# Decoder layer: convolution, differential and cross attention, gated mix, MLP

A Trainium2 kernel in Tile, and a series of changes to it. Each change is traced through the code, then its result is given.

Every weight product goes through `group`, which loads [128, 2, 512] blocks on the sync queue into `raw`, splits them into `whi` on ScalarE and `wlo` on VectorE, and accumulates hi·whi, hi·wlo and lo·whi in two of the four `acc` PSUM banks. Activations are transposed into hi and lo parts held by `Act` objects, whose 8 KiB tiles share 13 slots of tag `unit` with the other large tiles. Normalisation, convolution, attention heads and transposes are generators, advanced by `x_prep`, by `side_step` at most one step per lane and weight block, or drained by `finish` when their result is needed. Tile derives the semaphores from the accesses and gives the slots of a tag in the order in which the code first writes its tiles. `later` adds issue-order edges only.

## The inputs

The reference program's inputs, by name, type and shape:

~~~text
x: float32 [1, 256, 2048]
mem: float32 [1, 256, 2048]
positions: int32 [1, 256]
g_mix: float32 [1, 2048]
w_in: float32 [1, 2048, 12288]
w_dw: float32 [1, 31, 1024]
b_dw: float32 [1, 1024]
g_conv_ln: float32 [1, 1024]
b_conv_ln: float32 [1, 1024]
w_conv_out: float32 [1, 1024, 2048]
lambda_q1: float32 [1, 128]
lambda_k1: float32 [1, 128]
lambda_q2: float32 [1, 128]
lambda_k2: float32 [1, 128]
g_subln: float32 [1, 256]
w_da_out: float32 [1, 1024, 2048]
g_mem: float32 [1, 2048]
w_mem_kv: float32 [1, 2048, 2048]
w_xa_out: float32 [1, 1024, 2048]
w_mix_out: float32 [1, 2048, 2048]
g_mlp: float32 [1, 2048]
w_up: float32 [1, 2048, 8192]
w_down: float32 [1, 8192, 2048]
g_final: float32 [2048]
~~~

## The kernel

This version passes the check below.

~~~python
from contextlib import ExitStack, nullcontext
import numpy as np
import concourse.bass as bass
import concourse.tile as tile
from concourse import mybir
from concourse.masks import make_identity
from concourse._compat import with_exitstack
F32 = mybir.dt.float32
F32R = mybir.dt.float32r
I32 = mybir.dt.int32
U32 = mybir.dt.uint32
AF = mybir.ActivationFunctionType
ALU = mybir.AluOpType
AX = mybir.AxisListType
PSUM = bass.MemoryType.PSUM
P = 128
D = 2048
S = 256
NT = S // P
CH = 1024
TAPS = 31
DH = 128
DFF = 8192
EPS = 1e-6
G = 512
KB = 2
CONV_RATE = 0.6
NORM_RATE = 1.0
WARM = 8
LAMBDA_INIT = 0.8 - 0.6
NEG = -3.0e38
TWO_PI = float(np.nextafter(np.float32(2 * np.pi), np.float32(0)))
def _turn_pieces(n):
    digits = "0.15915494309189533576888376337251436203445964574045644874766734405889679763"
    from fractions import Fraction
    rest = Fraction(digits)
    out = []
    for i in range(n):
        ulp = Fraction(1, 2 ** (14 + 12 * i))
        q = rest // ulp
        out.append(float(q * ulp))
        rest -= q * ulp
    return out
class Act:
    def __init__(self, pool, name, nkt):
        self.name = name
        self.nkt = nkt
        self.pool = pool
        self.hi_u = {}
        self.lo_u = {}
        self.tasks = [None] * nkt
    def _unit(self, d, part, kt):
        u = kt // 8
        if u not in d:
            d[u] = self.pool.tile([P, 8, S], F32R, tag="unit", name=f"{self.name}_{part}{u}")
        return d[u]
    def hi(self, kt, n=1):
        return self._unit(self.hi_u, "hi", kt)[:, kt % 8 : kt % 8 + n, :]
    def lo(self, kt, n=1):
        return self._unit(self.lo_u, "lo", kt)[:, kt % 8 : kt % 8 + n, :]
class Task:
    def __init__(self, gen, rate=1.0):
        self.gen = gen
        self.rate = rate
        self.credit = 0.0
        self.done = False
    def tick(self):
        self.credit += self.rate
        while self.credit > 0.999:
            self.credit -= 1.0
            self.step()
    def step(self):
        if not self.done:
            try:
                next(self.gen)
            except StopIteration:
                self.done = True
    def finish(self):
        while not self.done:
            self.step()
@with_exitstack
def decoder_layer_kernel(
    ctx: ExitStack,
    tc: tile.TileContext,
    x, mem, positions, g_mix, w_in, w_dw, b_dw, g_conv_ln, b_conv_ln, w_conv_out,
    lambda_q1, lambda_k1, lambda_q2, lambda_k2, g_subln, w_da_out,
    g_mem, w_mem_kv, w_xa_out, w_mix_out, g_mlp, w_up, w_down, g_final, inv_freq,
    out,
):
    nc = tc.nc
    x, mem, out = x[0], mem[0], out[0]
    w_in, w_conv_out, w_da_out, w_mem_kv = w_in[0], w_conv_out[0], w_da_out[0], w_mem_kv[0]
    w_xa_out, w_mix_out, w_up, w_down = w_xa_out[0], w_mix_out[0], w_up[0], w_down[0]
    const = ctx.enter_context(tc.tile_pool(name="const", bufs=1))
    units = ctx.enter_context(tc.tile_pool(name="units", bufs=13))
    wpool = ctx.enter_context(tc.tile_pool(name="wpool", bufs=3))
    work = ctx.enter_context(tc.tile_pool(name="work", bufs=2))
    psum = ctx.enter_context(tc.tile_pool(name="psum", bufs=2, space=PSUM))
    mark = [None]
    first_load = []
    lanes = {"t": [], "conv": [], "a0": [], "a1": []}
    def spawn(gen, lane="t", rate=1.0):
        t = Task(gen, rate)
        lanes[lane].append(t)
        return t
    def prune():
        for lane in lanes.values():
            lane[:] = [t for t in lane if not t.done]
    def side_step():
        for lane in lanes.values():
            if lane:
                lane[0].tick()
        prune()
    def later(ins, first):
        tc.add_manual_dep(
            ins.ins, first.ins.name,
            mybir.DependencyInfo(mybir.DependencyClass.NoSync, mybir.DependencyReason.DATA),
            reason="issue order",
        )
    def finish(*tasks):
        for t in tasks:
            if t is not None:
                t.finish()
    ident = const.tile([P, P], F32, name="ident")
    neg_half = const.tile([P, 8], F32, name="neg_half")
    ones = const.tile([P, P], F32, name="ones")
    with tc.high_priority():
        nc.vector.memset(neg_half, -0.5)
        nc.vector.memset(ones, 1.0 / CH)
        make_identity(nc, ident)
        pw = psum.tile([P, P], F32, tag="at", name="pw")
        for _ in range(WARM):
            nc.tensor.matmul(pw, ones, ones, start=True, stop=True)
        warm = const.tile([P, 1], F32, name="warm")
        nc.scalar.activation(warm, neg_half[:, 0:1], AF.Square)
    def transpose(dst, src):
        k = src.shape[0]
        nc.tensor.transpose(dst, src, ident[:k, :k])
    vecs = (("g_mix", g_mix), ("g_mem", g_mem), ("g_mlp", g_mlp), ("b_dw", b_dw),
            ("g_ln", g_conv_ln), ("b_ln", b_conv_ln), ("g_sub", g_subln))
    col = {}
    n_vec = 0
    for nm, ap in vecs:
        col[nm] = n_vec
        n_vec += ap.shape[1] // P
    vec = const.tile([P, n_vec], F32, name="vec")
    rows_a = const.tile([16, P], F32, name="rows_a")
    rows_b = const.tile([n_vec - 16, P], F32, name="rows_b")
    nc.scalar.dma_start(rows_a, g_mix.rearrange("o (c p) -> (o c) p", p=P))
    def columns(rows, c0):
        n = rows.shape[0]
        pv = psum.tile([P, 512], F32, tag="at", name="pv")
        transpose(pv[:, :n], rows)
        nc.vector.tensor_copy(vec[:, c0 : c0 + n], pv[:, :n])
    def vcol(nm, i):
        return vec[:, col[nm] + i : col[nm] + i + 1]
    def rsqrt_of(ss, n, dim, name):
        m = const.tile([P, n], F32, name=name + "_m")
        nc.vector.tensor_scalar(m, ss, 1.0 / dim, EPS, ALU.mult, ALU.add)
        rv = const.tile([P, n], F32, name=name)
        nc.gpsimd.tensor_tensor(rv, m, neg_half[:, :n], op=ALU.pow)
        return rv
    def both(f):
        seen = []
        def g(t, ps):
            seen.append(ps)
            if len(seen) == NT:
                f(seen)
        return g
    def by_tok(a):
        return [a[:, t, :] for t in range(NT)]
    def to_parts(src, dst, kt0, nkt, gname=None):
        for b in range(0, nkt, 2):
            ps = psum.tile([P, 2, S], F32, tag="tr", name="tr")
            for c in range(2):
                for t in range(NT):
                    transpose(ps[:, c, t * P : (t + 1) * P], src[t][:, (b + c) * P : (b + c + 1) * P])
            yield
            k = kt0 + b
            if gname is None:
                nc.scalar.copy(dst.hi(k, 2), ps)
                nc.vector.tensor_tensor(dst.lo(k, 2), ps, dst.hi(k, 2).bitcast(F32), op=ALU.subtract)
            else:
                for c in range(2):
                    g = vcol(gname, k + c)
                    nc.scalar.activation(dst.hi(k + c), ps[:, c : c + 1, :], AF.Copy, scale=g)
                for c in range(2):
                    g = vcol(gname, k + c)
                    nc.vector.scalar_tensor_tensor(
                        dst.lo(k + c), ps[:, c : c + 1, :], g, dst.hi(k + c).bitcast(F32), ALU.mult, ALU.subtract
                    )
            yield
    def block_transpose(src, dst):
        B = 32
        for q in range(P // B):
            for c in range(P // B):
                for t in range(NT):
                    nc.vector.transpose(
                        dst[c * B : (c + 1) * B, :, t * P + q * B : t * P + (q + 1) * B],
                        src[t].rearrange("p (j c k) -> p j c k", c=P // B, k=B)[q * B : (q + 1) * B, :, c, :],
                    )
            yield
    def block_transpose2(src, dst):
        B = 32
        out_v = dst.rearrange("p j (t s) -> p t j s", t=NT)
        in_v = src.rearrange("p t (j c k) -> p t j c k", c=P // B, k=B)
        for q in range(P // B):
            for c in range(P // B):
                nc.vector.transpose(
                    out_v[c * B : (c + 1) * B, :, :, q * B : (q + 1) * B], in_v[q * B : (q + 1) * B, :, :, c, :]
                )
            yield
    def to_parts_dve(src, dst, kt0, gname=None):
        st = work.tile([P, G // P, S], F32, tag="chunk", name="st", bufs=4)
        yield from (block_transpose if isinstance(src, list) else block_transpose2)(src, st)
        for b in range(0, G // P, 2):
            k = kt0 + b
            if gname is None:
                nc.scalar.copy(dst.hi(k, 2), st[:, b : b + 2, :])
                nc.vector.tensor_tensor(dst.lo(k, 2), st[:, b : b + 2, :], dst.hi(k, 2).bitcast(F32), op=ALU.subtract)
            else:
                for c in range(2):
                    nc.scalar.activation(
                        dst.hi(k + c), st[:, b + c : b + c + 1, :], AF.Copy, scale=vcol(gname, k + c)
                    )
                for c in range(2):
                    nc.vector.scalar_tensor_tensor(
                        dst.lo(k + c), st[:, b + c : b + c + 1, :], vcol(gname, k + c),
                        dst.hi(k + c).bitcast(F32), ALU.mult, ALU.subtract,
                    )
            yield
    def transpose_plain(src, dst, kt0, nkt):
        for b in range(0, nkt, 2):
            ps = psum.tile([P, 2, S], F32, tag="tr", name="tr")
            for c in range(2):
                for t in range(NT):
                    transpose(ps[:, c, t * P : (t + 1) * P], src[t][:, (b + c) * P : (b + c + 1) * P])
            yield
            nc.scalar.copy(dst[:, kt0 + b : kt0 + b + 2, :], ps)
            yield
    def group(w, r0, c0, act, evac, prep=None, split=0):
        nkt = act.nkt
        nkb = nkt // KB
        ps = [psum.tile([P, G], F32, tag="acc", name=f"acc{t}", bufs=4) for t in range(NT)]
        def products(t, kt, whi, wlo):
            hi, lo = act.hi(kt)[:, 0, :], act.lo(kt)[:, 0, :]
            tt = slice(t * P, (t + 1) * P)
            c = kt % KB
            nc.tensor.matmul(ps[t], hi[:, tt], whi[:, c, :], start=kt == 0, stop=False)
            nc.tensor.matmul(ps[t], hi[:, tt], wlo[:, c, :], start=False, stop=False)
            return nc.tensor.matmul(ps[t], lo[:, tt], whi[:, c, :], start=False, stop=kt == nkt - 1)
        held = []
        for kb in range(nkb):
            k = kb * KB
            if prep is not None:
                prep(k)
            raw = wpool.tile([P, KB, G], F32, tag="raw", name="raw", bufs=5)
            ld = nc.sync.dma_start(
                raw, w[r0 + k * P : r0 + (k + KB) * P, c0 : c0 + G].rearrange("(c p) n -> p c n", p=P)
            )
            if prep is not None and kb < 2:
                later(ld, first_load[kb])
            whi = wpool.tile([P, KB, G], F32R, tag="whi", name="whi", bufs=4)
            wlo = wpool.tile([P, KB, G], F32R, tag="wlo", name="wlo")
            with tc.high_priority():
                nc.scalar.copy(whi, raw)
                nc.vector.tensor_tensor(wlo, raw, whi.bitcast(F32), op=ALU.subtract)
            if kb >= nkb - split:
                held.append((k, whi, wlo))
                continue
            for c in range(KB):
                finish(act.tasks[k + c])
                for t in range(NT):
                    mark[0] = products(t, k + c, whi, wlo)
            side_step()
        for k, _, _ in held:
            finish(*act.tasks[k : k + KB])
        mm = None
        for t in range(NT):
            with tc.issue_after(mm.ins) if mm is not None else nullcontext():
                for k, whi, wlo in held:
                    for c in range(KB):
                        mm = products(t, k + c, whi, wlo)
            evac(t, ps[t])
    def chunk_squares(xin, ssum, c):
        junk = work.tile([P, G], F32, tag="t2k", name="junk", bufs=4)
        for t in range(NT):
            nc.scalar.activation(junk, xin[:, t, :], AF.Square, accum_out=ssum[:, t, c : c + 1])
        yield
    def load_chunk(src, c, cuts):
        xin = work.tile([P, NT, G], F32, tag="chunk", name="xin", bufs=4)
        n = G // cuts
        for i in range(cuts):
            cols = slice(c * G + i * n, c * G + (i + 1) * n)
            first_load.append(
                nc.sync.dma_start(xin[:, :, i * n : (i + 1) * n], src[:, cols].rearrange("(t p) n -> p t n", p=P))
            )
        return xin
    def sum_rsqrt(ssum, dim, name):
        tot = const.tile([P, NT], F32, name=name + "_t")
        nc.vector.tensor_reduce(tot, ssum, AX.X, ALU.add)
        return rsqrt_of(tot, NT, dim, name)
    xT = Act(units, "xT", 16)
    ss_x = const.tile([P, NT, 4], F32, name="ss_x")
    rinv = {}
    x_parts = {}
    x_squares = []
    def x_prep(k):
        c = k // 4
        if k % 4 == 0:
            xin = load_chunk(x, c, 2 if c == 0 else 1)
            if c == 0:
                columns(rows_a, 0)
            x_parts[c] = Task(to_parts(by_tok(xin), xT, c * 4, 4, "g_mix"))
            x_squares.append(spawn(chunk_squares(xin, ss_x, c)))
        for _ in range(2):
            x_parts[c].step()
    cosT = const.tile([P, NT, DH // 2], F32, name="cosT")
    sinT = const.tile([P, NT, DH // 2], F32, name="sinT")
    taps = const.tile([P, TAPS * 8], F32, name="taps")
    lam = const.tile([P, 1], F32, name="lam")
    gsub = const.tile([P, 2], F32, name="gsub")
    def load_vectors():
        for nm, ap in vecs[1:]:
            r = col[nm] - 16
            nc.sync.dma_start(rows_b[r : r + ap.shape[1] // P, :], ap.rearrange("o (c p) -> (o c) p", p=P))
            yield
        yield
        columns(rows_b, 16)
        yield
    def load_taps():
        pw = psum.tile([P, 512], F32, tag="at", name="pw")
        for h in range(2):
            transpose(pw[:, h * 124 : (h + 1) * 124], dwr[:, h, :])
        nc.vector.tensor_copy(taps, pw[:, : TAPS * 8])
        yield
    def tables():
        nc.vector.tensor_tensor(prod, lams[:, 0:2, :], lams[:, 2:4, :], op=ALU.mult)
        dots = work.tile([P, 2], F32, name="dots", bufs=1)
        nc.vector.tensor_reduce(dots, prod, AX.X, ALU.add)
        ex = work.tile([P, 2], F32, name="ex", bufs=1)
        nc.scalar.activation(ex, dots, AF.Exp)
        yield
        nc.vector.tensor_scalar(lam, ex[:, 0:1], ex[:, 1:2], LAMBDA_INIT, ALU.subtract, ALU.add)
        nc.vector.tensor_scalar_mul(gsub, vec[:, col["g_sub"] : col["g_sub"] + 2], 1.0 - LAMBDA_INIT)
        yield
        H2 = DH // 2
        posf = work.tile([P, NT], F32, name="posf", bufs=1)
        nc.vector.tensor_copy(posf, pos_i)
        tmp = work.tile([P, 8, NT, H2], F32, tag="chunk", name="tmp", bufs=4)
        ang, ah, al, turn = (tmp[:, i] for i in range(4))
        frs = [tmp[:, 4], tmp[:, 5]]
        wholes = [tmp[:, 6].bitcast(I32), tmp[:, 7].bitcast(I32)]
        turns = 0
        for t in range(NT):
            nc.vector.tensor_scalar_mul(ang[:, t, :], invf, posf[:, t : t + 1])
        yield
        nc.vector.tensor_scalar(
            ah.bitcast(U32), ang.bitcast(U32), 0xFFFFF000, None, ALU.bitwise_and
        )
        nc.vector.tensor_tensor(al, ang, ah, op=ALU.subtract)
        yield
        first = True
        for part, n in ((al, 4), (ah, 5)):
            for cst in reversed(_turn_pieces(n)):
                whole, fr = wholes[turns % 2], frs[turns % 2]
                turns += 1
                nc.vector.tensor_scalar(whole, part, cst, None, ALU.mult)
                if first:
                    nc.vector.scalar_tensor_tensor(turn, part, cst, whole, ALU.mult, ALU.subtract)
                    first = False
                else:
                    nc.vector.scalar_tensor_tensor(fr, part, cst, whole, ALU.mult, ALU.subtract)
                    nc.vector.tensor_tensor(turn, turn, fr, op=ALU.add)
                yield
        for dst, shift in ((sinT, 0.0), (cosT, 0.25)):
            whole, fr = wholes[turns % 2], frs[turns % 2]
            turns += 1
            nc.vector.tensor_scalar(whole, turn, shift, None, ALU.add)
            nc.vector.scalar_tensor_tensor(fr, turn, shift, whole, ALU.add, ALU.subtract)
            nc.scalar.activation(dst, fr, AF.Sin, scale=TWO_PI)
            yield
    uT = units.tile([P, 8, S], F32, tag="unit", name="uT")
    conv = units.tile([P, 8, S], F32, tag="unit", name="conv")
    cvT = Act(units, "cvT", 8)
    sig = {}
    def evac_b(g):
        def f(ps):
            sig[g] = work.tile([P, NT, G], F32, tag="chunk", bufs=4, name="sig")
            if g == 0:
                finish(*x_squares)
                rinv["x"] = sum_rsqrt(ss_x, D, "rinv_x")
            for t in range(NT):
                nc.scalar.activation(sig[g][:, t, :], ps[t], AF.Sigmoid, scale=rinv["x"][:, t : t + 1])
        return both(f)
    conv_tasks = []
    def conv_half(g):
        u = sig[g]
        yield from transpose_plain(by_tok(u), uT, g * 4, 4)
        cbs = range(g * 4, g * 4 + 4)
        for d in range(TAPS):
            for cb in cbs:
                i = (TAPS - 1 - d) * 8 + cb
                w = taps[:, i : i + 1]
                if d == 0:
                    ins = nc.vector.tensor_scalar(
                        conv[:, cb, :], uT[:, cb, :], w, vcol("b_dw", cb), ALU.mult, ALU.add
                    )
                else:
                    ins = nc.vector.scalar_tensor_tensor(
                        conv[:, cb, d:], uT[:, cb, : S - d], w, conv[:, cb, d:], ALU.mult, ALU.add
                    )
                later(ins, mark[0])
            yield
    def conv_norm():
        finish(*conv_tasks)
        lnt = work.tile([P, 4, S], F32, tag="chunk", name="lnt", bufs=4)
        var, std, rstd, nwt = (lnt[:, i, :] for i in range(4))
        pm = psum.tile([P, S], F32, tag="tr", name="pm")
        for h in range(2):
            hs = slice(h * P, (h + 1) * P)
            nc.vector.tensor_reduce(nwt[:, hs], conv[:, :, hs].rearrange("p c s -> p s c"), AX.X, ALU.add)
            yield
        nc.tensor.matmul(pm, ones, nwt, start=True, stop=True)
        yield
        for cb in range(8):
            nc.vector.tensor_tensor(conv[:, cb, :], conv[:, cb, :], pm, op=ALU.subtract)
            if cb % 4 == 3:
                yield
        for cb in range(8):
            sq = work.tile([P, S], F32, tag="ln", name="sq", bufs=4)
            nc.scalar.activation(sq, conv[:, cb, :], AF.Square)
            if cb == 0:
                first = sq
            else:
                nc.vector.tensor_tensor(nwt, first if cb == 1 else nwt, sq, op=ALU.add)
            if cb % 2:
                yield
        pvar = psum.tile([P, S], F32, tag="tr", name="pvar")
        nc.tensor.matmul(pvar, ones, nwt, start=True, stop=True)
        yield
        nc.vector.tensor_scalar(var, pvar, EPS, None, ALU.add)
        nc.scalar.activation(std, var, AF.Sqrt)
        yield
        nc.vector.reciprocal(rstd, std)
        yield
        nc.vector.tensor_tensor(nwt, rstd, rstd, op=ALU.mult)
        nc.vector.tensor_tensor(nwt, nwt, var, op=ALU.mult)
        nc.vector.tensor_scalar(nwt, nwt, -0.5, 1.5, ALU.mult, ALU.add)
        nc.vector.tensor_tensor(rstd, rstd, nwt, op=ALU.mult)
        yield
        for cb in range(8):
            nc.vector.tensor_tensor(conv[:, cb, :], conv[:, cb, :], rstd, op=ALU.mult)
            if cb % 4 == 3:
                yield
        for cb in range(8):
            g, b = vcol("g_ln", cb), vcol("b_ln", cb)
            sg = work.tile([P, S], F32, tag="ln", name="sg", bufs=4)
            nc.scalar.activation(sg, conv[:, cb, :], AF.Sigmoid, scale=g, bias=b)
            y = work.tile([P, S], F32, tag="ln", name="y", bufs=4)
            nc.scalar.activation(y, conv[:, cb, :], AF.Identity, scale=g, bias=b)
            yield
            nc.vector.tensor_tensor(y, y, sg, op=ALU.mult)
            nc.scalar.copy(cvT.hi(cb)[:, 0, :], y)
            nc.vector.tensor_tensor(cvT.lo(cb)[:, 0, :], y, cvT.hi(cb)[:, 0, :].bitcast(F32), op=ALU.subtract)
            yield
    def evac_a(g):
        def f(ps):
            for t in range(NT):
                nc.vector.scalar_tensor_tensor(
                    sig[g][:, t, :], ps[t], rinv["x"][:, t : t + 1], sig[g][:, t, :], ALU.mult, ALU.mult
                )
            if g == 0:
                finish(t_vec, t_taps)
            conv_tasks.append(spawn(conv_half(g), "conv", CONV_RATE))
        return both(f)
    memT = Act(units, "memT", 16)
    ss_mem = const.tile([P, NT, 4], F32, name="ss_mem")
    def load_mem(c):
        xin = load_chunk(mem, c, 1)
        yield
        yield from to_parts(by_tok(xin), memT, c * 4, 4, "g_mem")
        yield from chunk_squares(xin, ss_mem, c)
        if c == 3:
            rinv["mem"] = sum_rsqrt(ss_mem, D, "rinv_mem")
        yield
    group(w_in, 0, CH, xT, evac_b(0), prep=x_prep)
    invf = const.tile([P, DH // 2], F32, name="invf")
    later(nc.gpsimd.dma_start(invf, inv_freq.partition_broadcast(P)), mark[0])
    pos_i = const.tile([P, NT], I32, name="pos_i")
    later(nc.gpsimd.dma_start(pos_i, positions.rearrange("o (t p) -> p (o t)", p=P)), mark[0])
    scr = work.tile([P, 8, P], F32, tag="chunk", name="scr", bufs=4)
    dwr, lams, prod = scr[:124, 0:2, :], scr[:, 2:6, :], scr[:, 6:8, :]
    later(
        nc.gpsimd.dma_start(dwr, w_dw[0].rearrange("t (c p) -> (t c) p", p=P).rearrange("(h q) p -> q h p", h=2)), mark[0]
    )
    for i, ap in enumerate((lambda_q1, lambda_q2, lambda_k1, lambda_k2)):
        later(nc.gpsimd.dma_start(lams[:, i, :], ap[0].partition_broadcast(P)), mark[0])
    t_vec = spawn(load_vectors())
    t_taps = spawn(load_taps())
    group(w_in, 0, 0, xT, evac_a(0))
    t_mem = [spawn(load_mem(c)) for c in range(4)]
    memT.tasks = [t_mem[kt // 4] for kt in range(16)]
    group(w_in, 0, CH + G, xT, evac_b(1))
    group(w_in, 0, G, xT, evac_a(1))
    t_norm = spawn(conv_norm(), "conv", NORM_RATE)
    cvT.tasks = [t_norm] * 8
    kxT = units.tile([P, 8, S], F32, tag="unit", name="kxT")
    vx = units.tile([P, NT, CH], F32, tag="unit", name="vx")
    def evac_kx(g):
        def f(ps):
            if g == 0:
                finish(*t_mem)
            kx = work.tile([P, NT, G], F32, tag="chunk", bufs=4, name="kx")
            for t in range(NT):
                nc.scalar.activation(kx[:, t, :], ps[t], AF.Copy, scale=rinv["mem"][:, t : t + 1])
            kx_tasks.append(spawn(block_transpose2(kx, kxT[:, g * 4 : g * 4 + 4, :])))
        return both(f)
    def evac_vx(g):
        def f(ps):
            for t in range(NT):
                nc.scalar.activation(vx[:, t, g * G : (g + 1) * G], ps[t], AF.Copy, scale=rinv["mem"][:, t : t + 1])
        return both(f)
    kx_tasks = []
    t_tables = spawn(tables())
    for g in range(2):
        group(w_mem_kv, 0, g * G, memT, evac_kx(g))
    for g in range(2):
        group(w_mem_kv, 0, CH + g * G, memT, evac_vx(g))
    xqT = units.tile([P, 8, S], F32, tag="unit", name="xqT")
    xq_tasks = []
    def evac_xq(g):
        def f(ps):
            xq = work.tile([P, NT, G], F32, tag="chunk", bufs=4, name="xq")
            for t in range(NT):
                nc.scalar.activation(xq[:, t, :], ps[t], AF.Copy, scale=rinv["x"][:, t : t + 1])
            xq_tasks.append(spawn(block_transpose2(xq, xqT[:, g * 4 : g * 4 + 4, :])))
        return both(f)
    for g in range(2):
        group(w_in, 0, 5120 + g * G, xT, evac_xq(g))
    xaT = Act(units, "xaT", 8)
    def cross_head(h):
        ps = psum.tile([P, NT, S], F32, tag="at", name="xs")
        for t in range(NT):
            for db in range(2):
                nc.tensor.matmul(
                    ps[:, t, :], xqT[:, 2 * h + db, t * P : (t + 1) * P], kxT[:, 2 * h + db, :],
                    start=db == 0, stop=db == 1,
                )
        yield
        nm = work.tile([P, NT], F32, tag="nm", name="xnm")
        nc.vector.tensor_reduce(nm, ps, AX.X, ALU.max)
        nc.vector.tensor_scalar_mul(nm, nm, -1.0 / 16)
        yield
        p = work.tile([P, NT, S], F32, tag="t2k", name="xp", bufs=4)
        z = work.tile([P, NT], F32, tag="z", name="xz")
        for t in range(NT):
            nc.scalar.activation(
                p[:, t, :], ps[:, t, :], AF.Exp, bias=nm[:, t : t + 1], scale=1.0 / 16, accum_out=z[:, t : t + 1]
            )
        yield
        rz = work.tile([P, NT], F32, tag="rz", name="xrz")
        nc.vector.reciprocal(rz, z)
        for t in range(NT):
            nc.scalar.activation(p[:, t, :], p[:, t, :], AF.Copy, scale=rz[:, t : t + 1])
        yield
        pt = psum.tile([P, 2, S], F32, tag="at", name="xpt")
        for mb in range(2):
            for t in range(NT):
                transpose(pt[:, mb, t * P : (t + 1) * P], p[:, t, mb * P : (mb + 1) * P])
        yield
        pT = work.tile([P, 2, S], F32, tag="t2k", name="xpT", bufs=4)
        nc.scalar.copy(pT, pt)
        yield
        po = psum.tile([P, 2, S], F32, tag="at", name="xo")
        for db in range(2):
            for mb in range(2):
                c0 = h * 256 + db * P
                nc.tensor.matmul(po[:, db, :], vx[:, mb, c0 : c0 + P], pT[:, mb, :], start=mb == 0, stop=mb == 1)
        yield
        nc.scalar.copy(xaT.hi(2 * h, 2), po)
        nc.vector.tensor_tensor(xaT.lo(2 * h, 2), po, xaT.hi(2 * h, 2).bitcast(F32), op=ALU.subtract)
        yield
    def cross():
        finish(*kx_tasks, *xq_tasks)
        for h in range(4):
            yield from cross_head(h)
    t_cross = spawn(cross(), "a0")
    xaT.tasks = [t_cross] * 8
    qT = units.tile([P, 8, S], F32, tag="unit", name="qT")
    kT = units.tile([P, 8, S], F32, tag="unit", name="kT")
    vda = units.tile([P, NT, CH], F32, tag="unit", name="vda")
    qk_tasks = []
    def evac_rope(dst, g):
        def f(ps):
            finish(t_tables)
            H2 = DH // 2
            rot = work.tile([P, NT, G], F32, tag="chunk", bufs=4, name="rot")
            for t in range(NT):
                sc = rinv["x"][:, t : t + 1]
                cs = cosT[:, t, :].unsqueeze(1).to_broadcast([P, 8, H2])
                sn = sinT[:, t, :].unsqueeze(1).to_broadcast([P, 8, H2])
                pv8 = ps[t].rearrange("p (a d) -> p a d", d=H2)
                ac = work.tile([P, 8, H2], F32, tag="t2k", name="ropec", bufs=4)
                as_ = work.tile([P, 8, H2], F32, tag="t2k", name="ropes", bufs=4)
                nc.vector.scalar_tensor_tensor(ac, pv8, sc, cs, ALU.mult, ALU.mult)
                nc.vector.scalar_tensor_tensor(as_, pv8, sc, sn, ALU.mult, ALU.mult)
                c2 = ac.rearrange("p (m h) d -> p m h d", h=2)
                s2 = as_.rearrange("p (m h) d -> p m h d", h=2)
                o2 = rot[:, t, :].rearrange("p (m h d) -> p m h d", h=2, d=H2)
                nc.vector.tensor_tensor(o2[:, :, 0, :], c2[:, :, 0, :], s2[:, :, 1, :], op=ALU.subtract)
                nc.vector.tensor_tensor(o2[:, :, 1, :], c2[:, :, 1, :], s2[:, :, 0, :], op=ALU.add)
            qk_tasks.append(spawn(transpose_plain(by_tok(rot), dst, g * 4, 4)))
        return both(f)
    def evac_v(g):
        def f(ps):
            for t in range(NT):
                nc.scalar.activation(vda[:, t, g * G : (g + 1) * G], ps[t], AF.Copy, scale=rinv["x"][:, t : t + 1])
        return both(f)
    for g in range(2):
        group(w_in, 0, 2048 + g * G, xT, evac_rope(qT, g))
    for g in range(2):
        group(w_in, 0, 3072 + g * G, xT, evac_rope(kT, g))
    ready_v = []
    daT = Act(units, "daT", 8)
    def diff_head(h):
        s_sb = []
        sall = work.tile([P, 768], F32, name="score", bufs=2)
        for t in range(NT):
            nk = (t + 1) * P
            ps = psum.tile([P, 2, S], F32, tag="at", name="ds")
            for m in range(2):
                nc.tensor.matmul(
                    ps[:, m, :nk], qT[:, 2 * h + m, t * P : (t + 1) * P], kT[:, 2 * h + m, :nk],
                    start=True, stop=True,
                )
            sc = sall[:, 256 * t : 256 * t + 2 * nk].rearrange("p (m k) -> p m k", m=2)
            nc.scalar.activation(sc, ps[:, :, :nk], AF.Copy, scale=float(DH) ** -0.5)
            nc.gpsimd.affine_select(
                sc[:, :, t * P : nk], sc[:, :, t * P : nk], pattern=[[0, 2], [-1, P]],
                compare_op=ALU.is_ge, fill=NEG, base=0, channel_multiplier=1,
            )
            s_sb.append(sc)
            yield
        nms, zs = [], []
        for t in range(NT):
            nm = work.tile([P, 2], F32, tag="nm", name="dnm")
            nc.vector.tensor_reduce(nm, s_sb[t], AX.X, ALU.max, negate=True)
            nms.append(nm)
        yield
        for t in range(NT):
            z = work.tile([P, 2], F32, tag="z", name="dz")
            for m in range(2):
                nc.scalar.activation(
                    s_sb[t][:, m, :], s_sb[t][:, m, :], AF.Exp, bias=nms[t][:, m : m + 1], accum_out=z[:, m : m + 1]
                )
            zs.append(z)
        yield
        for t in range(NT):
            rz = work.tile([P, 2], F32, tag="rz", name="drz")
            nc.vector.reciprocal(rz, zs[t])
            zs[t] = rz
        for t in range(NT):
            nc.vector.tensor_scalar(
                s_sb[t][:, 1, :], s_sb[t][:, 1, :], zs[t][:, 1:2], lam, ALU.mult, ALU.mult
            )
        for t in range(NT):
            nc.vector.scalar_tensor_tensor(
                s_sb[t][:, 0, :], s_sb[t][:, 0, :], zs[t][:, 0:1], s_sb[t][:, 1, :], ALU.mult, ALU.subtract
            )
        yield
        while not ready_v:
            yield
        blocks = [(0, 0), (1, 0), (1, 1)]
        pt = psum.tile([P, 3, P], F32, tag="at", name="dpt")
        for i, (t, kb) in enumerate(blocks):
            transpose(pt[:, i, :], s_sb[t][:, 0, kb * P : (kb + 1) * P])
        yield
        aT = work.tile([P, 3, P], F32, tag="t2k", name="aT", bufs=4)
        nc.scalar.copy(aT, pt)
        yield
        po = psum.tile([P, NT, S], F32, tag="at", name="do")
        for i, (t, kb) in enumerate(blocks):
            nc.tensor.matmul(
                po[:, t, :], aT[:, i, :], vda[:, kb, h * 256 : (h + 1) * 256], start=kb == 0, stop=kb == t
            )
        yield
        ss = work.tile([P, NT], F32, tag="oss", name="oss")
        o = work.tile([P, NT, S], F32, tag="t2k", name="o", bufs=4)
        for t in range(NT):
            nc.scalar.activation(o[:, t, :], po[:, t, :], AF.Square, accum_out=ss[:, t : t + 1])
        ms = work.tile([P, NT], F32, tag="oms", name="oms")
        nc.vector.tensor_scalar(ms, ss, 1.0 / 256, EPS, ALU.mult, ALU.add)
        ro = work.tile([P, NT], F32, tag="oro", name="oro")
        nc.gpsimd.tensor_tensor(ro, ms, neg_half[:, :NT], op=ALU.pow)
        yield
        for t in range(NT):
            nc.scalar.activation(o[:, t, :], po[:, t, :], AF.Copy, scale=ro[:, t : t + 1])
        yield
        pt2 = psum.tile([P, 2, S], F32, tag="at", name="dot")
        for eb in range(2):
            for t in range(NT):
                transpose(pt2[:, eb, t * P : (t + 1) * P], o[:, t, eb * P : (eb + 1) * P])
        yield
        for eb in range(2):
            kt = 2 * h + eb
            nc.scalar.activation(daT.hi(kt)[:, 0, :], pt2[:, eb, :], AF.Copy, scale=gsub[:, eb : eb + 1])
        for eb in range(2):
            kt = 2 * h + eb
            nc.vector.scalar_tensor_tensor(
                daT.lo(kt)[:, 0, :], pt2[:, eb, :], gsub[:, eb : eb + 1], daT.hi(kt)[:, 0, :].bitcast(F32),
                ALU.mult, ALU.subtract,
            )
        yield
    def diff(h):
        finish(*qk_tasks)
        yield from diff_head(h)
    t_diff = [spawn(diff(h), f"a{h % 2}") for h in range(4)]
    daT.tasks = [t_diff[kt // 2] for kt in range(8)]
    for g in range(2):
        group(w_in, 0, 4096 + g * G, xT, evac_v(g))
    ready_v.append(True)
    gates = {}
    def gate_group(i, c):
        def f(ps):
            gates[i, c] = work.tile([P, NT, G], F32, tag="gate", name="gate", bufs=4)
            for t in range(NT):
                nc.scalar.activation(gates[i, c][:, t, :], ps[t], AF.Sigmoid, scale=rinv["x"][:, t : t + 1])
        group(w_in, 0, 6144 + i * D + c * G, xT, both(f))
    mT = Act(units, "mT", 16)
    NC4 = D // G
    def products(c):
        mg = work.tile([P, NT, G], F32, tag="chunk", bufs=4, name="mg")
        for j, (i, w, act) in enumerate(((2, w_xa_out, xaT), (1, w_da_out, daT), (0, w_conv_out, cvT))):
            def f(ps, i=i, j=j):
                for t in range(NT):
                    gt = gates[i, c][:, t, :]
                    if j == 0:
                        nc.vector.tensor_tensor(mg[:, t, :], ps[t], gt, op=ALU.mult)
                    else:
                        nc.vector.tensor_tensor(gt, ps[t], gt, op=ALU.mult)
                for t in range(NT):
                    gt = gates[i, c][:, t, :]
                    if j > 0:
                        nc.vector.tensor_tensor(mg[:, t, :], mg[:, t, :], gt, op=ALU.add)
            group(w, 0, c * G, act, both(f))
        tk = spawn(to_parts_dve(mg, mT, c * 4))
        mT.tasks[c * 4 : c * 4 + 4] = [tk] * 4
    for c in range(NC4):
        for i in range(3):
            gate_group(i, c)
        products(c)
    x1 = [units.tile([P, D], F32, tag="unit", name=f"x1_{t}") for t in range(NT)]
    for t in range(NT):
        later(nc.gpsimd.dma_start(x1[t], x[t * P : (t + 1) * P, :]), mark[0])
    gfin = units.tile([P, D], F32, tag="unit", name="gfin")
    later(nc.gpsimd.dma_start(gfin, g_final.partition_broadcast(P)), mark[0])
    x1T = Act(units, "x1T", 16)
    ss1 = const.tile([P, NT, 4], F32, name="ss1")
    def squares(src, dst, c):
        for t in range(NT):
            junk = work.tile([P, G], F32, tag="t2k", name="junk", bufs=4)
            nc.scalar.activation(junk, src[t][:, c * G : (c + 1) * G], AF.Square, accum_out=dst[:, t, c : c + 1])
    def x1_task(c):
        yield from to_parts_dve([x1[t][:, c * G : (c + 1) * G] for t in range(NT)], x1T, c * 4, "g_mlp")
        squares(x1, ss1, c)
        if c == NC4 - 1:
            rinv["mlp"] = sum_rsqrt(ss1, D, "rinv_mlp")
        yield
    for c in range(NC4):
        def f(ps, c=c):
            for t in range(NT):
                xs = x1[t][:, c * G : (c + 1) * G]
                nc.vector.tensor_tensor(xs, ps[t], xs, op=ALU.add)
            tk = spawn(x1_task(c))
            x1T.tasks[c * 4 : c * 4 + 4] = [tk] * 4
        group(w_mix_out, 0, c * G, mT, both(f))
    ss2 = const.tile([P, NT, 8], F32, name="ss2")
    def final_scale(t):
        tot = const.tile([P, 1], F32, name=f"tot{t}")
        nc.vector.tensor_reduce(tot, ss2[:, t, :], AX.X, ALU.add)
        rv = rsqrt_of(tot, 1, D, f"rinv_fin{t}")
        for c in range(NC4):
            xs = x1[t][:, c * G : (c + 1) * G]
            if c == NC4 - 1:
                nc.vector.scalar_tensor_tensor(xs, xs, rv, gfin[:, c * G : (c + 1) * G], ALU.mult, ALU.mult)
            elif c % 2 == 1:
                nc.scalar.activation(xs, xs, AF.Copy, scale=rv)
            else:
                nc.vector.tensor_scalar_mul(xs, xs, rv)
            nc.sync.dma_start(out[t * P : (t + 1) * P, c * G : (c + 1) * G], xs)
    for j in range(DFF // D):
        uu = Act(units, f"ff{j}", 16)
        for g in range(4):
            def f(ps, g=g, uu=uu):
                ru = work.tile([P, NT, G], F32, tag="chunk", bufs=4, name="ru")
                for t in range(NT):
                    nc.scalar.activation(ru[:, t, :], ps[t], AF.Relu, scale=rinv["mlp"][:, t : t + 1])
                for t in range(NT):
                    nc.scalar.activation(ru[:, t, :], ru[:, t, :], AF.Square)
                tk = spawn(to_parts_dve(ru, uu, g * 4))
                uu.tasks[g * 4 : g * 4 + 4] = [tk] * 4
            group(w_up, 0, j * D + g * G, x1T, both(f))
        for c in range(NC4):
            last = j == DFF // D - 1
            H = G // 2
            def f(t, ps, c=c, last=last):
                xs = x1[t][:, c * G : (c + 1) * G]
                if not last:
                    nc.vector.tensor_tensor(xs, ps, xs, op=ALU.add)
                    return
                for h in range(2):
                    hs = slice(h * H, (h + 1) * H)
                    nc.vector.tensor_tensor(xs[:, hs], ps[:, hs], xs[:, hs], op=ALU.add)
                for h in range(2):
                    hs = slice(h * H, (h + 1) * H)
                    junk = work.tile([P, H], F32, tag="t2k", name="junk", bufs=4)
                    i = 2 * c + h
                    nc.scalar.activation(junk, xs[:, hs], AF.Square, accum_out=ss2[:, t, i : i + 1])
                if c == NC4 - 1:
                    final_scale(t)
                else:
                    nc.vector.tensor_tensor(xs, xs, gfin[:, c * G : (c + 1) * G], op=ALU.mult)
            group(w_down, j * D, c * G, uu, f, split=3 if last and c == NC4 - 1 else 0)
_INS = ["x", "mem", "positions", "g_mix", "w_in", "w_dw", "b_dw", "g_conv_ln", "b_conv_ln", "w_conv_out",
        "lambda_q1", "lambda_k1", "lambda_q2", "lambda_k2", "g_subln", "w_da_out",
        "g_mem", "w_mem_kv", "w_xa_out", "w_mix_out", "g_mlp", "w_up", "w_down", "g_final"]
_OUT = (1, S, D)
def kernel(**inputs):
    import concourse.bacc as _bacc
    from concourse.bass_utils import run_bass_kernel_spmd as _run
    nc = _bacc.Bacc("TRN2", target_bir_lowering=False, num_devices=1)
    arrays, args = {}, []
    values = {n: np.ascontiguousarray(inputs[n]) for n in _INS}
    e = np.arange(0, DH, 2) / DH
    values["inv_freq"] = np.float32(1) / (10000.0 ** e).astype(np.float32)
    for name, a in values.items():
        arrays[f"in_{name}_dram"] = a
        args.append(nc.dram_tensor(f"in_{name}_dram", a.shape, mybir.dt.from_np(a.dtype), kind="ExternalInput").ap())
    args.append(nc.dram_tensor("out_0_dram", _OUT, F32, kind="ExternalOutput").ap())
    with tile.TileContext(nc, schedule_with_timeline_sim=True) as tc:
        decoder_layer_kernel(tc, *args)
    r = _run(nc, [arrays], core_ids=[0])
    return r.results[0]["out_0_dram"]
~~~

## The check

Each version is built for the chip and then run in the instruction-level simulator with its race detector on. The run must end, and the outputs must be finite and agree with the reference within bounds. A version can fail by a data race (a PSUM bank conflict among them), a semaphore race, a deadlock, NaN or inf, wrong values, a read of memory that it has not written, or a refusal by the build. The simulator fills memory that was never written with NaN and refuses most reads of bytes that still belong to an earlier tile. Tile gives a tile its slot at its first write; tiles of one tag take their slots in the order in which the code first writes them, while other ready work may be reordered; a deadlock over slots is found when the kernel is built.

## Change 1, to the kernel above

~~~diff
--- before.py
+++ after.py
@@ -190,29 +190,20 @@
                         dst.lo(k + c), ps[:, c : c + 1, :], g, dst.hi(k + c).bitcast(F32), ALU.mult, ALU.subtract
                     )
             yield
-    def block_transpose(src, dst):
-        B = 32
-        for q in range(P // B):
-            for c in range(P // B):
-                for t in range(NT):
-                    nc.vector.transpose(
-                        dst[c * B : (c + 1) * B, :, t * P + q * B : t * P + (q + 1) * B],
-                        src[t].rearrange("p (j c k) -> p j c k", c=P // B, k=B)[q * B : (q + 1) * B, :, c, :],
-                    )
-            yield
     def block_transpose2(src, dst):
         B = 32
         out_v = dst.rearrange("p j (t s) -> p t j s", t=NT)
         in_v = src.rearrange("p t (j c k) -> p t j c k", c=P // B, k=B)
         for q in range(P // B):
             for c in range(P // B):
-                nc.vector.transpose(
+                ins = nc.vector.transpose(
                     out_v[c * B : (c + 1) * B, :, :, q * B : (q + 1) * B], in_v[q * B : (q + 1) * B, :, :, c, :]
                 )
+                later(ins, mark[0])
             yield
     def to_parts_dve(src, dst, kt0, gname=None):
         st = work.tile([P, G // P, S], F32, tag="chunk", name="st", bufs=4)
-        yield from (block_transpose if isinstance(src, list) else block_transpose2)(src, st)
+        yield from block_transpose2(src, st)
         for b in range(0, G // P, 2):
             k = kt0 + b
             if gname is None:
@@ -750,27 +741,28 @@
         for i in range(3):
             gate_group(i, c)
         products(c)
-    x1 = [units.tile([P, D], F32, tag="unit", name=f"x1_{t}") for t in range(NT)]
-    for t in range(NT):
-        later(nc.gpsimd.dma_start(x1[t], x[t * P : (t + 1) * P, :]), mark[0])
+    x1u = [units.tile([P, 2, NT, G], F32, tag="unit", name=f"x1_{u}") for u in range(NC4 // 2)]
+    x1c = [x1u[c // 2][:, c % 2] for c in range(NC4)]
+    for c in range(NC4):
+        later(
+            nc.gpsimd.dma_start(x1c[c], x[:, c * G : (c + 1) * G].rearrange("(t p) n -> p t n", p=P)), mark[0]
+        )
     gfin = units.tile([P, D], F32, tag="unit", name="gfin")
     later(nc.gpsimd.dma_start(gfin, g_final.partition_broadcast(P)), mark[0])
     x1T = Act(units, "x1T", 16)
     ss1 = const.tile([P, NT, 4], F32, name="ss1")
-    def squares(src, dst, c):
+    def x1_task(c):
+        yield from to_parts_dve(x1c[c], x1T, c * 4, "g_mlp")
         for t in range(NT):
             junk = work.tile([P, G], F32, tag="t2k", name="junk", bufs=4)
-            nc.scalar.activation(junk, src[t][:, c * G : (c + 1) * G], AF.Square, accum_out=dst[:, t, c : c + 1])
-    def x1_task(c):
-        yield from to_parts_dve([x1[t][:, c * G : (c + 1) * G] for t in range(NT)], x1T, c * 4, "g_mlp")
-        squares(x1, ss1, c)
+            nc.scalar.activation(junk, x1c[c][:, t, :], AF.Square, accum_out=ss1[:, t, c : c + 1])
         if c == NC4 - 1:
             rinv["mlp"] = sum_rsqrt(ss1, D, "rinv_mlp")
         yield
     for c in range(NC4):
         def f(ps, c=c):
             for t in range(NT):
-                xs = x1[t][:, c * G : (c + 1) * G]
+                xs = x1c[c][:, t, :]
                 nc.vector.tensor_tensor(xs, ps[t], xs, op=ALU.add)
             tk = spawn(x1_task(c))
             x1T.tasks[c * 4 : c * 4 + 4] = [tk] * 4
@@ -781,7 +773,7 @@
         nc.vector.tensor_reduce(tot, ss2[:, t, :], AX.X, ALU.add)
         rv = rsqrt_of(tot, 1, D, f"rinv_fin{t}")
         for c in range(NC4):
-            xs = x1[t][:, c * G : (c + 1) * G]
+            xs = x1c[c][:, t, :]
             if c == NC4 - 1:
                 nc.vector.scalar_tensor_tensor(xs, xs, rv, gfin[:, c * G : (c + 1) * G], ALU.mult, ALU.mult)
             elif c % 2 == 1:
@@ -805,7 +797,7 @@
             last = j == DFF // D - 1
             H = G // 2
             def f(t, ps, c=c, last=last):
-                xs = x1[t][:, c * G : (c + 1) * G]
+                xs = x1c[c][:, t, :]
                 if not last:
                     nc.vector.tensor_tensor(xs, ps, xs, op=ALU.add)
                     return
~~~

The change stores the residual as column chunks `x1c` inside two `x1u` tiles, drops `block_transpose`, and adds an issue-order edge from `mark[0]` to each transpose in `block_transpose2`. Two things are to be checked: whether every load, update, transpose and store of `x1c` addresses the same tokens and columns, and whether the edges from `mark[0]` form no cycle with data or slot waits.

`x1u` is two [P, 2, NT, G] tiles of 8 KiB, and `x1c[c]` is half c % 2 of tile c // 2. The load's `"(t p) n -> p t n"` puts token t·128+p, column c·512+n, at [p, t, n]. The evacuation adds `ps[t]`, whose rows are the tokens from t·128, into `x1c[c][:, t, :]`, and `final_scale` stores that slice to `out[t * P : (t + 1) * P, c * G : (c + 1) * G]`. `block_transpose2` moves column j·128+c·32+k to partition c·32+k of row j for both `t` at once, the same 32×32 blocks that `block_transpose` wrote one `t` at a time. The four uses agree.

`mark[0]` is the last unheld weight matmul already emitted when a transpose is traced, so each edge points backwards in the code. That matmul reads parts whose writes were emitted before it. Its `acc` slots are freed by evacuations two groups back, and the `chunk` slots those need are freed by work emitted earlier, with any block transposes in it tied to earlier marks. The chain only descends. The `unit` tag has `mT` 4, `x1u` 2, `gfin` and `x1T` 4 there, 11 of 13.

Verdict: it passes the check.

Result: the version passed the check.

## Change 2, on top of change 1

~~~diff
--- before.py
+++ after.py
@@ -27,6 +27,9 @@
 CONV_RATE = 0.6
 NORM_RATE = 1.0
 WARM = 8
+WB = 4
+AHEAD = 3
+HOLD = 1
 LAMBDA_INIT = 0.8 - 0.6
 NEG = -3.0e38
 TWO_PI = float(np.nextafter(np.float32(2 * np.pi), np.float32(0)))
@@ -59,10 +62,10 @@
     def lo(self, kt, n=1):
         return self._unit(self.lo_u, "lo", kt)[:, kt % 8 : kt % 8 + n, :]
 class Task:
-    def __init__(self, gen, rate=1.0):
+    def __init__(self, gen, rate=1.0, hold=0):
         self.gen = gen
         self.rate = rate
-        self.credit = 0.0
+        self.credit = -float(hold) * rate
         self.done = False
     def tick(self):
         self.credit += self.rate
@@ -99,8 +102,8 @@
     mark = [None]
     first_load = []
     lanes = {"t": [], "conv": [], "a0": [], "a1": []}
-    def spawn(gen, lane="t", rate=1.0):
-        t = Task(gen, rate)
+    def spawn(gen, lane="t", rate=1.0, hold=0):
+        t = Task(gen, rate, hold)
         lanes[lane].append(t)
         return t
     def prune():
@@ -199,7 +202,7 @@
                 ins = nc.vector.transpose(
                     out_v[c * B : (c + 1) * B, :, :, q * B : (q + 1) * B], in_v[q * B : (q + 1) * B, :, :, c, :]
                 )
-                later(ins, mark[0])
+                later(ins, lo_mark[0])
             yield
     def to_parts_dve(src, dst, kt0, gname=None):
         st = work.tile([P, G // P, S], F32, tag="chunk", name="st", bufs=4)
@@ -229,6 +232,53 @@
             yield
             nc.scalar.copy(dst[:, kt0 + b : kt0 + b + 2, :], ps)
             yield
+    plan = []
+    def plan_groups():
+        def add(w, c0, rows=D, r0=0):
+            plan.append((w, r0, c0, rows // P // KB))
+        for c0 in (CH, 0, CH + G, G):
+            add(w_in, c0)
+        for g in range(4):
+            add(w_mem_kv, g * G)
+        for c0 in (5120, 2048, 3072, 4096):
+            add(w_in, c0)
+            add(w_in, c0 + G)
+        for c in range(D // G):
+            for i in range(3):
+                add(w_in, 6144 + i * D + c * G)
+            for w in (w_xa_out, w_da_out, w_conv_out):
+                add(w, c * G, CH)
+        for c in range(D // G):
+            add(w_mix_out, c * G)
+        for j in range(DFF // D):
+            for g in range(4):
+                add(w_up, j * D + g * G)
+            for c in range(D // G):
+                add(w_down, c * G, D, j * D)
+    plan_groups()
+    at = [0]
+    stream = ((w, r0, c0, kb) for w, r0, c0, nkb in plan for kb in range(nkb))
+    ready = []
+    lo_mark = [None]
+    def produce(after=None):
+        job = next(stream, None)
+        if job is None:
+            return
+        w, r0, c0, kb = job
+        r = r0 + kb * KB * P
+        raw = wpool.tile([P, KB, G], F32, tag="raw", name="raw", bufs=4)
+        ld = nc.sync.dma_start(raw, w[r : r + KB * P, c0 : c0 + G].rearrange("(c p) n -> p c n", p=P))
+        if after is not None:
+            later(ld, after)
+        whi = wpool.tile([P, KB, G], F32R, tag="whi", name="whi", bufs=WB)
+        wlo = wpool.tile([P, KB, G], F32R, tag="wlo", name="wlo", bufs=WB)
+        with tc.high_priority():
+            nc.scalar.copy(whi, raw)
+            lo_mark[0] = nc.vector.tensor_tensor(wlo, raw, whi.bitcast(F32), op=ALU.subtract)
+        ready.append((whi, wlo))
+    def produce_now():
+        produce()
+        return ready.pop(0)
     def group(w, r0, c0, act, evac, prep=None, split=0):
         nkt = act.nkt
         nkb = nkt // KB
@@ -241,21 +291,19 @@
             nc.tensor.matmul(ps[t], hi[:, tt], wlo[:, c, :], start=False, stop=False)
             return nc.tensor.matmul(ps[t], lo[:, tt], whi[:, c, :], start=False, stop=kt == nkt - 1)
         held = []
+        assert plan[at[0]] == (w, r0, c0, nkb)
+        at[0] += 1
         for kb in range(nkb):
             k = kb * KB
             if prep is not None:
                 prep(k)
-            raw = wpool.tile([P, KB, G], F32, tag="raw", name="raw", bufs=5)
-            ld = nc.sync.dma_start(
-                raw, w[r0 + k * P : r0 + (k + KB) * P, c0 : c0 + G].rearrange("(c p) n -> p c n", p=P)
-            )
-            if prep is not None and kb < 2:
-                later(ld, first_load[kb])
-            whi = wpool.tile([P, KB, G], F32R, tag="whi", name="whi", bufs=4)
-            wlo = wpool.tile([P, KB, G], F32R, tag="wlo", name="wlo")
-            with tc.high_priority():
-                nc.scalar.copy(whi, raw)
-                nc.vector.tensor_tensor(wlo, raw, whi.bitcast(F32), op=ALU.subtract)
+                if kb < 2:
+                    produce(first_load[kb])
+            else:
+                for _ in range(2):
+                    if len(ready) <= AHEAD:
+                        produce()
+            whi, wlo = ready.pop(0) if ready else produce_now()
             if kb >= nkb - split:
                 held.append((k, whi, wlo))
                 continue
@@ -735,7 +783,7 @@
                     if j > 0:
                         nc.vector.tensor_tensor(mg[:, t, :], mg[:, t, :], gt, op=ALU.add)
             group(w, 0, c * G, act, both(f))
-        tk = spawn(to_parts_dve(mg, mT, c * 4))
+        tk = spawn(to_parts_dve(mg, mT, c * 4), hold=HOLD)
         mT.tasks[c * 4 : c * 4 + 4] = [tk] * 4
     for c in range(NC4):
         for i in range(3):
@@ -764,7 +812,7 @@
             for t in range(NT):
                 xs = x1c[c][:, t, :]
                 nc.vector.tensor_tensor(xs, ps[t], xs, op=ALU.add)
-            tk = spawn(x1_task(c))
+            tk = spawn(x1_task(c), hold=HOLD)
             x1T.tasks[c * 4 : c * 4 + 4] = [tk] * 4
         group(w_mix_out, 0, c * G, mT, both(f))
     ss2 = const.tile([P, NT, 8], F32, name="ss2")
@@ -790,7 +838,7 @@
                     nc.scalar.activation(ru[:, t, :], ps[t], AF.Relu, scale=rinv["mlp"][:, t : t + 1])
                 for t in range(NT):
                     nc.scalar.activation(ru[:, t, :], ru[:, t, :], AF.Square)
-                tk = spawn(to_parts_dve(ru, uu, g * 4))
+                tk = spawn(to_parts_dve(ru, uu, g * 4), hold=HOLD)
                 uu.tasks[g * 4 : g * 4 + 4] = [tk] * 4
             group(w_up, 0, j * D + g * G, x1T, both(f))
         for c in range(NC4):
~~~

The change loads and splits weights through a planned `stream` ahead of use, reorders transposes behind `lo_mark[0]`, and delays some tasks by `HOLD`. Two things are to be checked: whether `ready` hands each `group` its own blocks in `plan` order, and whether every `whi` or `wlo` slot taken by `produce` is freed by matmuls that do not wait on work ordered after `lo_mark[0]`.

`plan_groups` lists the `group` calls in call order; the four `g * G` columns of `w_mem_kv` cover both key and value calls because `CH` is 2·G. Its count `rows // P // KB` equals `nkt // KB`: 8 blocks, or 4 for the three `CH`-row weights. `produce` draws from one generator and appends to `ready`; `group` pops exactly one entry per `kb`. With equal counts and one order, each pop is the group's own block.

`whi` and `wlo` have 4 slots. `AHEAD` is 3, so the furthest block made in step n is n+3, and it takes the slot of block n−1. The readers of block n−1 were emitted before step n began. Transposes tied to the subtract of block n+3 are traced after it, so those readers cannot need them; matmuls of block n can, but they free a slot only for block n+4.

With `split=3` blocks 5 to 7 are held, block 7 comes from block 3's slot, and the stream is then empty. `HOLD` costs one tick, and `finish` ignores credit.

Verdict: it passes the check.

Result: the version passed the check.

## Change 3, on top of change 1

~~~diff
--- before.py
+++ after.py
@@ -92,7 +92,7 @@
     w_in, w_conv_out, w_da_out, w_mem_kv = w_in[0], w_conv_out[0], w_da_out[0], w_mem_kv[0]
     w_xa_out, w_mix_out, w_up, w_down = w_xa_out[0], w_mix_out[0], w_up[0], w_down[0]
     const = ctx.enter_context(tc.tile_pool(name="const", bufs=1))
-    units = ctx.enter_context(tc.tile_pool(name="units", bufs=13))
+    units = ctx.enter_context(tc.tile_pool(name="units", bufs=11))
     wpool = ctx.enter_context(tc.tile_pool(name="wpool", bufs=3))
     work = ctx.enter_context(tc.tile_pool(name="work", bufs=2))
     psum = ctx.enter_context(tc.tile_pool(name="psum", bufs=2, space=PSUM))
~~~

The change lowers the `units` pool from 13 slots to 11, with the `x1u` layout and the transpose order edges kept. Two things are to be checked: whether `daT` can get its slots while `xT`, `conv`, `xaT`, `qT`, `kT` and `vda` are held, and whether `mT` can get its slots while `xT`, `cvT`, `xaT` and `daT` still have readers to come.

After the first `conv_half` is spawned, 112 side steps pass up to `ready_v.append(True)`, and heads 0 and 1 need seven more to write `daT`. Two `conv_half` tasks of 36 steps at 0.6 take 120, so `conv_norm` writes `cvT` later. When `daT`'s lo part asks, `xT` 4, `conv`, `xaT` 2, `qT`, `kT`, `vda` and `daT`'s hi part hold all 11 slots.

`qT`, `kT` and `vda` wait for heads 2 and 3, whose `ds` needs an `at` slot; both hold `dot` tiles that the `daT.lo` write must read. `daT`'s hi part stays for `w_da_out`, whose four blocks fill the four `whi` slots awaiting the lo product. Later gate and `w_xa_out` weights, whose products are the last readers of `xT` and `xaT`, queue behind them. `conv` stays for `conv_norm`: three `y` and one `sg` fill the four `ln` slots, and each `y` waits for `cvT`, which queues behind `daT`. The circle is closed.

`mT` is first written after `cvT` and is never reached. Alone it would wait for gate groups that read no `mT`.

Verdict: it deadlocks.

Result: the version deadlocked.

~~~text
DeadlockException: Deadlock detected!
Tile daT_lo0_3557 (needed by I-3558, InstTensorScalarPtr from kernel.py::701) is waiting for a slot of tag 'unit' of pool 'units' (bufs=11); all of that tag's slots are held by conv_101, daT_hi0_3554, kT_2060, qT_2059, vda_2061, xT_hi0_116, xT_hi1_236, xT_lo0_119, xT_lo1_239, xaT_hi0_2270, xaT_lo0_2272.
Tile ds_3609 (needed by I-3610, InstMatmult from kernel.py::624) is waiting for a slot of tag 'at' of pool 'psum' (bufs=2); all of that tag's slots are held by dot_3522, dot_3527.
Tile y_4200 (needed by I-4201, InstActivation from kernel.py::452) is waiting for a slot of tag 'ln' of pool 'work' (bufs=4); all of that tag's slots are held by sg_4198, y_4059, y_4110, y_4153.
[cut]
~~~

## Change 4, on top of change 2

~~~diff
--- before.py
+++ after.py
@@ -279,17 +279,25 @@
     def produce_now():
         produce()
         return ready.pop(0)
-    def group(w, r0, c0, act, evac, prep=None, split=0):
+    def group(w, r0, c0, act, evac, prep=None, split=0, row_tiles=1):
         nkt = act.nkt
         nkb = nkt // KB
-        ps = [psum.tile([P, G], F32, tag="acc", name=f"acc{t}", bufs=4) for t in range(NT)]
+        acc = [
+            [psum.tile([P, G], F32, tag="acc", name=f"acc{t}{q}", bufs=4) for q in range(row_tiles)] for t in range(NT)
+        ]
+        ps = [a if row_tiles > 1 else a[0] for a in acc]
+        nrow = P // row_tiles
         def products(t, kt, whi, wlo):
             hi, lo = act.hi(kt)[:, 0, :], act.lo(kt)[:, 0, :]
             tt = slice(t * P, (t + 1) * P)
             c = kt % KB
-            nc.tensor.matmul(ps[t], hi[:, tt], whi[:, c, :], start=kt == 0, stop=False)
-            nc.tensor.matmul(ps[t], hi[:, tt], wlo[:, c, :], start=False, stop=False)
-            return nc.tensor.matmul(ps[t], lo[:, tt], whi[:, c, :], start=False, stop=kt == nkt - 1)
+            for act_part, w_part, first, last in (
+                (hi, whi, kt == 0, False), (hi, wlo, False, False), (lo, whi, False, kt == nkt - 1)
+            ):
+                for q in range(row_tiles):
+                    rows = slice(q * nrow, (q + 1) * nrow)
+                    mm = nc.tensor.matmul(acc[t][q], act_part[rows, tt], w_part[rows, c, :], start=first, stop=last)
+            return mm
         held = []
         assert plan[at[0]] == (w, r0, c0, nkb)
         at[0] += 1
@@ -772,17 +780,20 @@
         mg = work.tile([P, NT, G], F32, tag="chunk", bufs=4, name="mg")
         for j, (i, w, act) in enumerate(((2, w_xa_out, xaT), (1, w_da_out, daT), (0, w_conv_out, cvT))):
             def f(ps, i=i, j=j):
+                if j == 0:
+                    for t in range(NT):
+                        tmp = work.tile([P, G], F32, tag="t2k", name="sum", bufs=4)
+                        nc.scalar.copy(tmp, ps[t][0])
+                        nc.vector.tensor_tensor(tmp, ps[t][1], tmp, op=ALU.add)
+                        nc.vector.tensor_tensor(mg[:, t, :], tmp, gates[i, c][:, t, :], op=ALU.mult)
+                    return
                 for t in range(NT):
                     gt = gates[i, c][:, t, :]
-                    if j == 0:
-                        nc.vector.tensor_tensor(mg[:, t, :], ps[t], gt, op=ALU.mult)
-                    else:
-                        nc.vector.tensor_tensor(gt, ps[t], gt, op=ALU.mult)
+                    nc.vector.tensor_tensor(gt, ps[t], gt, op=ALU.mult)
                 for t in range(NT):
                     gt = gates[i, c][:, t, :]
-                    if j > 0:
-                        nc.vector.tensor_tensor(mg[:, t, :], mg[:, t, :], gt, op=ALU.add)
-            group(w, 0, c * G, act, both(f))
+                    nc.vector.tensor_tensor(mg[:, t, :], mg[:, t, :], gt, op=ALU.add)
+            group(w, 0, c * G, act, both(f), row_tiles=2 if j == 0 else 1)
         tk = spawn(to_parts_dve(mg, mT, c * 4), hold=HOLD)
         mT.tasks[c * 4 : c * 4 + 4] = [tk] * 4
     for c in range(NC4):
~~~

The change splits the contraction of the `w_xa_out` groups into two 64-row halves with separate accumulators, added during evacuation. Two things are to be checked: whether the four `acc` tiles of such a group get slots released by evacuations that do not depend on it, and whether each half accumulates all its products in its own `acc[t][q]` and both halves enter `mg` exactly once.

A `w_xa_out` group asks for `acc[0][0]`, `acc[0][1]`, `acc[1][0]` and `acc[1][1]`, all four `acc` slots. The two groups in front of it are gates 1 and 2 of the same `c`, evacuated by Sigmoid into `gate` tiles; their `gate` slots are fresh or come from the `products` of the preceding `c`. None of that reads this group. Its own evacuation needs `t2k` slots for `tmp`, whose earlier users, the heads and the preceding `tmp` tiles among them, do not read it either, so the following `w_da_out` group gets its two banks.

Rows 0–63 go to q = 0 and rows 64–127 to q = 1. Over eight `kt` each half receives 24 matmuls, the first with `start`, the last with `stop`. The Trainium skill's page "PSUM — Partial Sum Buffer" confines the clearing by a first matmul to one bank and keeps row tiles out of a shared bank; each `acc` tile has its own.

ScalarE copies `ps[t][0]` to `tmp`, VectorE adds `ps[t][1]` with a single PSUM input, and one product with `gates[2, c]` writes `mg[:, t, :]`. Each half enters once.

Verdict: it passes the check.

Result: the version passed the check.

## Change 5, on top of change 1

~~~diff
--- before.py
+++ after.py
@@ -196,10 +196,9 @@
         in_v = src.rearrange("p t (j c k) -> p t j c k", c=P // B, k=B)
         for q in range(P // B):
             for c in range(P // B):
-                ins = nc.vector.transpose(
+                nc.vector.transpose(
                     out_v[c * B : (c + 1) * B, :, :, q * B : (q + 1) * B], in_v[q * B : (q + 1) * B, :, :, c, :]
                 )
-                later(ins, mark[0])
             yield
     def to_parts_dve(src, dst, kt0, gname=None):
         st = work.tile([P, G // P, S], F32, tag="chunk", name="st", bufs=4)
~~~

The change removes the issue-order edge from `mark[0]` to each transpose in `block_transpose2`, leaving their placement to the scheduler. Two things are to be checked: whether the data dependencies on `src` and `dst` alone order each transpose after its producers and before its consumers, and whether the `chunk` and `unit` slots are still released in an order that lets the build finish.

`block_transpose2` reads `src`, written by an evacuation traced before the task was spawned, and its 16 transposes write disjoint 32-partition by 32-token blocks of `dst`. In `to_parts_dve` the copy and subtract that read `st` follow in the same generator. For `kxT` and `xqT`, `cross` runs `finish(*kx_tasks, *xq_tasks)` before it traces a read. `x1c[c]` is next written by `w_down`, traced after `finish` has drained `x1T`'s tasks. Tile therefore sees every read and write in the needed order and orders them by data alone.

The removed edges tied a transpose to a matmul that it does not read. Within a tag, first writes keep the code's order, so an earlier transpose cannot take the slot of a tile ahead of it; the set of waits only shrinks. In `unit`, `xT` 4, `conv`, `xaT` 2, `qT`, `kT`, `vda` and `daT` 2 make 12, and `cvT`'s hi part makes 13. With `daT` written, both `at` slots free, heads 2 and 3 finish reading `qT` and `kT`, and `cvT`'s lo part gets a slot.

Verdict: it passes the check.

Result: the version passed the check.

## Change 6, on top of change 1

~~~diff
--- before.py
+++ after.py
@@ -741,8 +741,7 @@
         for i in range(3):
             gate_group(i, c)
         products(c)
-    x1u = [units.tile([P, 2, NT, G], F32, tag="unit", name=f"x1_{u}") for u in range(NC4 // 2)]
-    x1c = [x1u[c // 2][:, c % 2] for c in range(NC4)]
+    x1c = [work.tile([P, NT, G], F32, name=f"x1_{c}", bufs=1) for c in range(NC4)]
     for c in range(NC4):
         later(
             nc.gpsimd.dma_start(x1c[c], x[:, c * G : (c + 1) * G].rearrange("(t p) n -> p t n", p=P)), mark[0]
~~~

The change moves the residual chunks `x1c` from two shared `unit` tiles to four separately named `work` tiles with `bufs=1`. Two things are to be checked: whether SBUF holds the four added `work` slots beside the unchanged `units`, `wpool`, `work` and `const` pools, and whether each `x1_{c}` name gets its own slot, so that all four chunks can be live together.

`units` keeps `bufs=13` tiles of [P, 8, S] F32, 8 KiB each: 104 KiB per partition. `wpool` has `raw` 5, `whi` 4 and `wlo` 3 of 4 KiB: 48 KiB. The Trainium skill's page "SBUF — State Buffer" gives 224 KiB per partition less 16 KiB of descriptor scratch, so 208 KiB. After 152 KiB, 56 KiB remain for `const` and `work` together.

`work` already needs `chunk` 4·4, `gate` 4·4, `t2k` 4·2, `ln` 4·1 and `score` 2·3, which is 50 KiB, plus the small statistics tiles. Each new chunk [P, NT, G] is 2·512·4 bytes, 4 KiB, and four of them raise `work` above 66 KiB. That exceeds 56 KiB before `const` has taken a byte.

The four tiles carry no tag and four names, `x1_0` to `x1_3`. Slots follow the name here, as `rsqrt_of` shows: in `const` with `bufs=1` its `rv` tiles for `rinv["x"]` and `rinv["mem"]` are live together. The chunks are thus separate, and all 16 KiB count. The pool `work` cannot be placed, and the build stops there.

Verdict: the build refuses it.

Result: the version was refused by the build.

~~~text
ValueError: Not enough space for pool "work" with 66.46875 kb per partition, max_allocated=0 in MemoryType.SB. There was 50.53125 kb per partition left
  Pool allocated at kernel.py:97
  line 833, in kernel: decoder_layer_kernel(tc, *args)
~~~
